# A change to a kernel

A Trainium2 kernel in raw Bass. Each change is traced through the code before it is run; then its result is given, and at the end why.

## The inputs

From the reference program:

~~~python
D_MODEL = 1024
BATCH = 1
SEQ = 256
DEPTH = 1
GRID_W = 64
CTX_LEN = 256
N_HEADS = 6
QK_NOPE_DIM = 128
QK_ROPE_DIM = 64
V_HEAD_DIM = 128
Q_LORA_RANK = 384
KV_LORA_RANK = 256
MLA_WIDTH = N_HEADS * V_HEAD_DIM
FOURIER_GROUPS = 4
FOURIER_GROUP_DIM = 64
FOURIER_WIDTH = FOURIER_GROUPS * FOURIER_GROUP_DIM
MIX_WIDTH = MLA_WIDTH + FOURIER_WIDTH
IN_PROJ_WIDTH = FOURIER_WIDTH + Q_LORA_RANK + KV_LORA_RANK + QK_ROPE_DIM
ROPE_BASE = 10000.0
Q_BLOCK = 128
N_EXPERTS = 32
TOP_K = 4
D_FF = 1024
SWIGLU_LIMIT = 7.0
SWIGLU_ALPHA = 1.702
EXPERT_BLOCK = 128
RMS_EPS = 1e-6
N_MOD = 6
D_A = D_MODEL // 2
GMLP_GROUPS = 4
GMLP_CHUNK = 128
D_B = D_MODEL // 2
CONV_WIDTH = 31
HEAD_DIM = 64
N_HEADS_2 = D_MODEL // 128
D_C = N_HEADS_2 * HEAD_DIM
MOBA_BLOCK = 256
MOBA_TOPK = 3
Q_CHUNK = 128
N_BRANCH = 3
D_BRANCH = 512
W_IN_COLS = 3 * D_A + 3 * D_B + 4 * D_C + N_BRANCH * D_MODEL
ALPHA = (2 * DEPTH) ** 0.25
BETA = (8 * DEPTH) ** -0.25
LN_EPS = 1e-5
DEPTH_3 = 2
N_MOD_3 = 9
def setup_inputs(seed=0):
    out = dict(first_inputs(seed))
    for name, value in second_inputs(seed + 1).items():
        if name != "x":
            out[name + "_2"] = value
    for name, value in third_inputs(seed + 2).items():
        if name != "x":
            out[name + "_3"] = value
    return out
def setup_inputs(seed=0):
    import zlib
    import numpy as np
    out = dict(_drawn_inputs(seed))
    spreads = {}
    factors = {'norm_ffn_post': 2.742,
     'norm_q_lat': 6.343,
     'b_gate': 8.0,
     'b_up': 8.0,
     'b_down': 8.0,
     'mod_b_3': 5.453,
     'norm_g_3': 3.539,
     'pool_scale_3': 6.277,
     'diff_lambda_3': 8.0,
     'diff_subln_g_3': 7.573}
    for name, (base, spread) in spreads.items():
        noise = np.random.default_rng([zlib.crc32(name.encode()), seed]).standard_normal(out[name].shape)
        drawn = base * np.exp(spread * noise) if base else spread * noise
        out[name] = jnp.asarray(drawn.astype(out[name].dtype))
    for name, factor in factors.items():
        out[name] = (out[name] * factor).astype(out[name].dtype)
    return out
~~~

## The kernel

This version passes the check below. Parts that the changes do not touch are left out, as marked.

~~~python
from contextlib import ExitStack, contextmanager
import concourse.bass as bass
import numpy as np
from concourse import mybir
F32 = mybir.dt.float32
F32R = mybir.dt.float32r
I32 = mybir.dt.int32
ALU = mybir.AluOpType
ACT = mybir.ActivationFunctionType
AX = mybir.AxisListType.X
P = 128
D = 1024
SEQ = 256
TT = SEQ // P
KT = D // P
RMS_EPS = 1e-6
LN_EPS = 1e-5
PIECE = 1024
H_MLA, NOPE, ROPE, VDIM = 6, 128, 64, 128
# ... lines 20 to 24 left out
SLOTS = 64
ITEMS = E + SEQ * TOPK // SLOTS
# ... lines 27 to 29 left out
LAYERS, DFF3, MODS3 = 2, 2816, 9
H3, DH3 = 8, 64
# ... lines 32 to 43 left out
class Signal:
    def __init__(self, nc, name, unit=1):
        self.sem, self.unit = nc.alloc_semaphore(name=name), unit
        self.sent, self.seen, self.turn, self.base = 0, {}, 0, 0
    def up(self):
        self.sent += self.unit
        return self.sem, self.unit
    def own(self, back=0):
        return self.sem, self.turn + (self.sent - back * self.unit)
    def next(self, eng, n=1):
        who = eng.engine
        self.seen[who] = self.seen.get(who, self.base) + n * self.unit
        return self.sem, self.turn + self.seen[who]
    def passed(self, eng, n):
        self.next(eng, n)
    def catch_up(self, eng, back=0):
        self.seen[eng.engine] = self.sent - back * self.unit
    def ahead(self, n=1):
        return self.sem, self.base + n * self.unit
@contextmanager
def turns(eng, count, *per_turn):
    with eng.Fori(0, count) as i:
        before = [(s.sent, s.seen.get(eng.engine, s.base)) for s, _ in per_turn]
# ... lines 67 to 69 left out
        for (s, n), (sent, seen) in zip(per_turn, before):
# ... lines 71 to 73 left out
            if dsent:
                s.sent += (count - 1) * n * s.unit
            if dseen:
                s.seen[eng.engine] += (count - 1) * n * s.unit
class Core:
    def __init__(self, ctx, nc, ins, out):
        self.nc, self.ins, self.out, self.ctx = nc, ins, out, ctx
        self.bank = [ctx.enter_context(nc.psum_tensor(f"bank{b}", [P, 512], F32)) for b in range(8)]
# ... lines 82 to 88 stand in the diff
        self.ones = sb("ones", [P, P])
        self.vec, n = {}, 0
        for group in VECTORS:
            for name, rows in group:
                self.vec[name] = n
# ... lines 94 to 98 left out
    def hold(self, name, shape):
        return self.ctx.enter_context(self.nc.sbuf_tensor(name, shape, F32, side="right"))
    def load_root(self, act):
        self.nc.scalar.activation(self.spare_column[:], self.ones[:, 0:1], ACT.Sqrt)
    def warm(self, pe, b, n):
        for _ in range(n):
            self.nc.tensor.matmul(self.bank[b][:, 0:P], self.ones[:], self.ones[:], start=True, stop=True)
    def clear_signals(self):
        self.nc.clear_and_free_semaphores([signal.sem for signal in self.stage_signals])
        self.stage_signals = []
# ... lines 109 to 114 left out
    def column(self, name, at=0, n=1):
        a = self.vec[name] + at
        return self.cols[:, a:a + n]
    def claim(self, pe, b):
        if self.filled[b].sent:
            pe.wait_ge(self.emptied[b].sem, self.filled[b].turn + self.filled[b].sent)
    def read(self, eng, b):
        return self.emptied[b].sem, self.filled[b].turn + self.filled[b].seen[eng.engine]
    def copied(self, pe, *banks):
# ... lines 124 to 131 stand in the diff
            signal.base, signal.seen = signal.sent, {}
        return self
    def __exit__(self, *a):
        return self.ctx.__exit__(*a)
# ... lines 136 to 142 stand in the diff
        return self.sem(name, 16)
    def block(self):
        return self.ctx.enter_context(self.nc.Block())
class RowTiles:
    def __init__(self, core, st, groups, home):
        self.core, self.tiles = core, []
        for group in groups:
            total, first = sum(r for _, r in group), core.vec[group[0][0]]
            for a in range(0, total, P):
                n = len(self.tiles)
                self.tiles.append((home[:, n, :], st.landed(f"rows{n}"), min(P, total - a), first + a, group, a))
    def sync(self, sp):
        for tile, landed, rows, _, group, a in self.tiles:
            r = 0
            if len(group) == 1:
                src = self.core.ins[group[0][0]]
                sp.dma_start(tile[0:rows, :], src[a:a + rows, :]).then_inc(*landed.up())
            else:
                for name, n in group:
                    sp.dma_start(tile[r:r + n, :], self.core.ins[name]).then_inc(*landed.up())
                    r += n
    def tensor(self, pe, b, first, end):
        at = self.tiles[first][3]
        for tile, landed, rows, column, group, _ in self.tiles[first:end]:
            pe.wait_ge(*landed.next(pe, len(group)))
            last = self.core.nc.tensor.transpose(self.core.bank[b][:, column - at:column - at + rows], tile[0:rows, :],
                                                 self.core.ident[0:rows, 0:rows])
        return last
    def columns(self, first, end):
        return self.tiles[first][3], self.tiles[end - 1][3] + self.tiles[end - 1][2]
class Constants:
    def __init__(self, core, st):
        self.core, self.nc, self.ins = core, core.nc, core.ins
        self.rows = RowTiles(core, st, VECTORS[:1], st.sb("rows", [P, 1, P]))
        self.ident_in = st.landed("ident_in")
        self.c_in = st.landed("c_in")
        self.craw = st.sb("craw", [P, len(CONDITIONS), KT])
        self.zeroed, self.conditioned = st.sem("pad_zeroed"), st.sem("conditioned")
# ... lines 181 to 188 left out
    def scalar(self, act):
        nc, core = self.nc, self.core
        act.wait_ge(*self.c_in.next(act, len(CONDITIONS)))
        act.wait_ge(*self.zeroed.next(act))
        for k in range(2):
            nc.scalar.activation(core.cpad[:, :, k], self.craw[:, k, :], ACT.Silu).then_inc(*self.conditioned.up())
        nc.scalar.activation(core.cact[:], self.craw[:, 2, :], ACT.Silu)
    def tensor(self, pe):
        self.core.claim(pe, 5)
        self.rows.tensor(pe, 5, 0, 1).then_inc(*self.core.filled[5].up())
    def vector(self, dve):
        first, end = self.rows.columns(0, 1)
        dve.wait_ge(*self.core.filled[5].next(dve))
        self.nc.vector.tensor_copy(self.core.cols[:, first:end], self.core.bank[5][:, 0:end - first])\
            .then_inc(*self.core.emptied[5].up())
def add_rows(dve, signal, c, src, dst, first=True, before=(None, None), bias=None):
    vec, half, done = dve, PIECE // 2, list(before)
    for j in range(src.shape[1]):
        for h in range(2):
# ... lines 208 to 215 left out
            sent = signal(j, h)
# ... lines 217 to 219 left out
class SideSums:
    def __init__(self, st, w, first, n_pieces, acc, n_turns, slot=None, bias=None):
        self.st, self.rows, self.acc, self.first = st, KT // 2, acc, first
        self.per_turn = n_pieces // n_turns
        self.n_pieces, self.before, self.n_turns = n_pieces, n_pieces % n_turns, n_turns
# ... lines 225 to 229 left out
        self.step = st.sem("side_step")
# ... lines 231 to 236 left out
    def gpsimd(self, pool, ready=None):
# ... lines 238 to 272 left out
class Norm:
    def __init__(self, st, x, hT, scale=None, shift=None, tag="", normalise=False, xn=None,
                 squared=False):
        self.st, self.x, self.hT, self.scale, self.shift = st, x, hT, scale, shift
        self.normalise, self.squared = normalise or scale is not None, squared
# ... lines 278 to 287 left out
    def scalar(self, act):
        self.scalar_rows(act)
        self.scalar_columns(act)
# ... lines 291 to 301 left out
        nc, core = self.st.nc, self.st.core
# ... lines 303 to 315 left out
    def vector(self, dve):
        self.vector_rows(dve)
        self.vector_columns(dve)
    def vector_rows(self, dve):
        vec = self.st.nc.vector
# ... lines 321 to 336 left out
        nc, core = self.st.nc, self.st.core
# ... lines 338 to 350 left out
    def tensor(self, pe, wait=True):
        nc, core = self.st.nc, self.st.core
# ... lines 353 to 369 left out
    def __init__(self, st, banks, row, y, junk):
        self.st, self.banks, self.row, self.y, self.junk = st, banks, row, y, junk
        self.small = st.sb("post_small", [P, 4, TT])
        self.sq = st.sb("post_sq", [P, TT, 2])
        self.squared, self.total, self.root, self.inv, self.added = [st.sem(f"post_{n}") for n in (
            "squared", "total", "root", "inv", "added")]
    def parts(self):
        for t in range(TT):
            for n in range(2):
                yield t, n, self.banks[2 * t + n], slice(n * 512, (n + 1) * 512)
    def scalar(self, act):
        core, run = self.st.core, self.st.nc.scalar.activation
# ... lines 382 to 392 left out
        core, vec, small = self.st.core, self.st.nc.vector, self.small
# ... lines 394 to 406 left out
def squares_of_x(core, act, added, banks):
    for t in range(TT):
        for n in range(2):
            act.wait_ge(*added.next(act))
            core.nc.scalar.activation(core.bank[banks[2 * t + n]][:], core.x[:, t, n * 512:(n + 1) * 512], ACT.Square,
                                      accum_out=core.sq[:, t, n:n + 1])
def mla(core):
    nc, ins = core.nc, core.ins
    tab = ins["tables"]
    with Stage(core, "mla") as st:
# ... lines 417 to 435 left out
        small_in, w_in_in = st.landed("small_in"), [st.landed(f"w_in_in{i}") for i in range(2)]
# ... lines 437 to 500 left out
            def _(pool):
                prep.gpsimd(pool)
                nc.gpsimd.memset(brows[:], 0.0).then_inc(*zeroed.up())
                nc.gpsimd.memset(wf[:], 0.0)
                nc.gpsimd.memset(sums[:], 0.0).then_inc(*sums_zeroed.up())
# ... lines 506 to 557 left out
        with Stage(core, "mla_heads") as s1:
# ... lines 559 to 590 left out
            step = s1.sem("step")
            SC = float(NOPE + ROPE) ** -0.5
# ... lines 593 to 600 left out
            def ready(eng, what):
                b, n = at[what]
                eng.wait_ge(core.filled[b].sem, n)
                return core.bank[b]
# ... lines 605 to 1092 left out
    first = j // ROWS * ROWS * P + j % ROWS
    return slice(first, first + (P - 1) * ROWS + 1, ROWS)
def route(core, item, gatesT, info, first_slot, expert_of, weights_of, n_items, ends_of, weights):
    nc, ins = core.nc, core.ins
# ... lines 1097 to 1101 left out
        w_in, b_in, small_in = st.landed("w_in"), st.landed("b_in"), st.landed("small_in")
        norm = Norm(st, core.x, core.hT, core.mod1[:, 5, :], core.mod1[:, 4, :], squared=True)
# ... lines 1104 to 1113 left out
        step, topped, exped, gated, masked, chosen, listed = [st.sem(n) for n in (
            "step", "topped", "exped", "gated", "masked", "chosen", "listed")]
        logits_copied, x_copied, xs_done = st.sem("logits_copied"), st.sem("x_copied"), st.sem("xs_done")
        by_expert = lambda a: a.rearrange("p t e -> p e t")
        block = st.block()
# ... lines 1119 to 1214 left out
            def then(op, signal=step):
                op.then_inc(*signal.up())
                dve.wait_ge(*signal.own())
# ... lines 1218 to 1289 left out
    def __init__(self, st):
        self.nc, self.ins, self.parts = st.nc, st.core.ins, KT // ROWS
        self.all = st.sb("raw", [P, 3 * self.parts * ROWS * D])
        self.raw = [self.all[:, i * ROWS * D:(i + 1) * ROWS * D].rearrange("p (k n) -> p k n", n=D)
                    for i in range(3 * self.parts)]
        self.landed = [st.sem(f"landed{i}").sem for i in range(3 * self.parts)]
    def load(self, sp, which, m, free=None):
        which = which if not isinstance(which, int) else slice(which, which + 1)
# ... lines 1298 to 1304 left out
def experts_tiled(core, item, y, gatesT, info, first_slot, expert_of, weights_of, n_items, ends_of, weights):
    nc, ins = core.nc, core.ins
    PARTS, C, HALF = KT // ROWS, 512, 64
    PIECES = 3 * PARTS
    raw, landed = weights.raw, weights.landed
    with Stage(core, "tiled") as st:
# ... lines 1311 to 1313 left out
        gate, up, sig, act_s = [st.sb(n, [P, KT * SLOTS]) for n in ("gate", "up", "sig", "act_s")]
# ... lines 1315 to 1319 left out
        LEAST = E
        items = nc.values_load(n_items[0:1, 0:1], min_val=LEAST, max_val=ITEMS)
        sem = lambda n: st.sem(n).sem
        used = [sem(f"used{i}") for i in range(PIECES)]
        g_copied, u_copied, y_copied = [sem(f"{n}_copied") for n in "guy"]
        g_turned, u_turned = sem("g_turned"), sem("u_turned")
        g_taken, u_taken, g_ready, sig_ready, act_ready = [sem(n) for n in (
            "g_taken", "u_taken", "g_ready", "sig_ready", "act_ready")]
# ... lines 1328 to 1330 left out
        own = sem("own")
        OWN = 9
        block = st.block()
# ... lines 1334 to 1372 left out
            def up(e, expert):
                after(pe, u_taken, e)
                product(expert, 1, U, lambda kt: tiles(xs)[:, kt % 4, kt // 4, :])
# ... lines 1376 to 1542 left out
    nc, ins = core.nc, core.ins
# ... lines 1544 to 1551 left out
        weights = core.experts_w
        item = FirstItem(st)
        route(core, item, gatesT, info, first_slot, expert_of, weights_of, n_items, ends_of, weights)
        core.ring = core.hold("ring", [P, 2, 4096])
        core.slot_in = [Signal(nc, f"slot_in{s}", 16) for s in range(2)]
        experts_tiled(core, item, y, gatesT, info, first_slot, expert_of, weights_of, n_items, ends_of, weights)
def second(core):
    nc, ins = core.nc, core.ins
    tab = ins["tables"]
    with Stage(core, "second") as st:
        pT = core.big
        A_U, A_V, A_G, B_VAL, B_GLU, B_G, C_Q, C_K, C_V, C_G, MERGE = range(0, 44, 4)
# ... lines 1564 to 1568 left out
        ring = core.ring
# ... lines 1570 to 1593 left out
        norm = Norm(st, core.x, core.hT)
# ... lines 1595 to 1599 left out
        SC = DH2 ** -0.5
        block = st.block()
# ... lines 1602 to 1767 left out
        def _(pool):
            side.gpsimd(pool)
            nc.gpsimd.memset(glu[:, :, 0:CONV - 1], 0.0).then_inc(*S["padded"].up())
# ... lines 1771 to 1800 left out
            run(glu[:, :, 0:SEQ], tiles(B_GLU), ACT.Square).then_inc(*S["squared"].up())
# ... lines 1802 to 1821 left out
        def _(dve):
            bank, vec, step = core.bank, nc.vector, S["step"]
            def then(op, signal=step):
                op.then_inc(*signal.up())
                dve.wait_ge(*signal.own())
# ... lines 1827 to 1946 left out
            for n in range(3):
                for q in range(4):
                    b = 4 + q
                    gate, mixed = tiles(MERGE + 8 * n + 2 * q, 2), mixedT[:, 2 * q:2 * q + 2, :]
# ... lines 1951 to 1980 left out
class FfnWeights:
    F = 256
    def __init__(self, core):
        flat = core.big[:].rearrange("p a b -> p (a b)")
        self.ins = core.ins
        self.wgu = flat[:, 0:8192].rearrange("p (s m k n) -> p s m k n", s=2, m=2, k=KT)
        self.wd = flat[:, 8192:12288].rearrange("p (s f n) -> p s f n", s=2, f=2)
        self.spare = flat[:, 12288:16384]
        self.gu_in = [Signal(core.nc, f"gu_in{s}", 16) for s in range(2)]
        self.wd_in = [Signal(core.nc, f"wd_in{s}", 16) for s in range(2)]
    @staticmethod
    def slots(layer, which):
        return (0, 1) if which == 0 else (1, 0)
    def load_gu(self, sp, layer, which, s, at):
        w_gu = self.ins["ffn_w_gu_3"][layer, which].rearrange("(k p) n -> p k n", p=P)
        for m in range(2):
            sp.dma_start(self.wgu[:, s, m], w_gu[:, :, at(m * DFF3)]).then_inc(*self.gu_in[s].up())
# ... lines 1998 to 2000 left out
    def step(self, n):
        return lambda o: slice(o + n * self.F, o + (n + 1) * self.F)
# ... lines 2003 to 2006 left out
class Seven:
    ORDER = ("p1", "p2", "p4", "p5", "p6", "p7", "p3")
    HALF = KT // 2
    def __init__(self, st, hT, turned, sums):
        self.st, self.nc, self.hT, self.t, self.s = st, st.nc, hT, turned, sums
        self.t_ready, self.summed, self.p1_ready = [st.sem(n) for n in ("t_ready", "summed", "p1_ready")]
        self.step = st.sem("seven_step")
    def vector_tokens(self, dve):
        core, half = self.st.core, self.HALF
# ... lines 2016 to 2027 left out
    def vector_weights(self, dve, w):
        half, s = self.HALF, self.s
# ... lines 2030 to 2037 left out
    def tensor(self, pe, w, first):
        core, half, t, s, hT = self.st.core, self.HALF, self.t, self.s, self.hT
        block = lambda f, r: lambda m, k: w[:, m, half * r + k, f * P:(f + 1) * P]
# ... lines 2041 to 2047 left out
        for i, name in enumerate(self.ORDER):
# ... lines 2049 to 2053 left out
            if name in sums:
                pe.wait_ge(*self.summed.next(pe, sums[name]))
            left, right = factors[name]
# ... lines 2057 to 2065 left out
    def scalar(self, act, out):
        core = self.st.core
        act.wait_ge(*core.filled[4].next(act))
        self.nc.scalar.activation(out[:, 0, :, 0:P], core.bank[4][:, 0:2 * P].rearrange("p (m n) -> p m n", m=2),
                                  ACT.Copy).then_inc(*self.p1_ready.up())
    def vector(self, dve, out, u):
        core, vec, step = self.st.core, self.nc.vector, self.step
        p = {name: core.bank[4 + i // 2][:, (i % 2) * 2 * P:(i % 2 + 1) * 2 * P].rearrange("p (m n) -> p m n", m=2)
             for i, name in enumerate(self.ORDER)}
        c11, c12, c21, c22 = out[:, 0, :, 0:P], out[:, 0, :, P:], out[:, 1, :, 0:P], out[:, 1, :, P:]
        u2, u3, u4 = [u[:, i] for i in range(3)]
# ... lines 2077 to 2079 left out
        dve.wait_ge(*self.p1_ready.next(dve))
        dve.wait_ge(*core.filled[6].next(dve))
        op(u2, c11, p["p6"]).then_inc(*step.up())
        op(c11, c11, p["p2"]).then_inc(*core.emptied[4].up())
        dve.wait_ge(*step.own())
        op(u3, u2, p["p7"]).then_inc(*core.emptied[6].up())
        op(u4, u2, p["p5"]).then_inc(*step.up())
        dve.wait_ge(*core.read(dve, 6))
        op(c22, u3, p["p5"])
        op(c21, u3, p["p4"], ALU.subtract).then_inc(*core.emptied[5].up())
        dve.wait_ge(*core.filled[7].next(dve))
        dve.wait_ge(*step.own())
        op(c12, u4, p["p3"]).then_inc(*core.emptied[7].up())
    def turn_vector(self, core):
        return [*[(core.filled[b], 2) for b in range(4, 8)], *[(core.emptied[b], 2) for b in range(4, 8)],
                (self.step, 4), (self.p1_ready, 2), (self.summed, 8)]
def ffn(core, layer, which, scale, shift, gate, beside=None, following=None, early=None, finish=()):
    nc, ins = core.nc, core.ins
    F = FfnWeights.F
    steps = DFF3 // F
# ... lines 2100 to 2106 stand in the diff
        norm = Norm(st, core.x, core.hT, scale, shift,
                    xn=weights.spare[:, 0:TT * D].rearrange("p (t n) -> p t n", t=TT), squared=True)
        sums_of_weights = st.sb("sums_of_weights", [P, 4 * KT * P])[:] if beside else core.ring[:, 0, :]
        seven = Seven(st, core.hT, weights.spare[:, TT * D:].rearrange("p (i k n) -> p i k n", i=4, n=P),
                      sums_of_weights.rearrange("p (i m k n) -> p i m k n", i=4, m=2, n=P))
        wd_used, silu_ready, act_ready, step, added = [st.sem(n) for n in (
            "wd_used", "silu_ready", "act_ready", "step", "added")]
        n_turns = (steps - 3) // 2
# ... lines 2115 to 2118 left out
        pool_row_in, raw_gate, gate_done = st.landed("pool_row_in"), st.sem("raw_gate"), st.sem("gate_done")
# ... lines 2120 to 2122 left out
        block = st.block()
# ... lines 2124 to 2135 left out
        def _(sp):
            if early:
                early(sp)
            def load(s, at, to=(layer, which), down_used=None):
                sp.wait_ge(*core.filled[7].next(sp))
                weights.load_gu(sp, *to, s, at)
                sp.wait_ge(*(down_used or wd_used.next(sp)))
# ... lines 2143 to 2152 left out
        def _(pe):
            bank = core.bank
            norm.tensor(pe, wait=False)
            def up(s, first=False):
                pe.wait_ge(*gu_in[s].next(pe, 2))
                seven.tensor(pe, wgu[:, s], first)
            def down(s, start=False, stop=False):
# ... lines 2160 to 2174 left out
            seen_by_pe = [x.seen.get(pe.engine, 0) for x in gu_in]
# ... lines 2176 to 2219 left out
        def _(act):
            norm.scalar(act)
            def silus(again=True):
                if again:
                    act.wait_ge(*act_ready.next(act))
                seven.scalar(act, gu)
                act.wait_ge(*core.emptied[7].next(act))
                nc.scalar.activation(gu[:, :, 0, :], gu[:, :, 0, :], ACT.Silu).then_inc(*silu_ready.up())
# ... lines 2228 to 2237 left out
            for i, (part, _, gate_row, own) in enumerate(finish):
# ... lines 2239 to 2242 left out
                for h in range(2):
                    act.wait_ge(*core.filled[b_of(n)].next(act))
                    nc.scalar.activation(gate_row[:, h * 512:(h + 1) * 512], core.bank[b_of(n)][:], ACT.Copy,
                                         scale=1.0 if part == 1 else 0.5).then_inc(*core.emptied[b_of(n)].up())
                    if own is not None:
                        act.wait_ge(*core.read(act, b_of(n)))
# ... lines 2249 to 2253 left out
        def _(dve):
            vec = nc.vector
            def weight_sums(s):
                dve.wait_ge(*gu_in[s].next(dve, 2))
                seven.vector_weights(dve, wgu[:, s])
            def products(s, following_sums=None, again=True):
                if again:
                    dve.wait_ge(*act_ready.own())
# ... lines 2262 to 2264 left out
                dve.wait_ge(*silu_ready.next(dve))
                vec.tensor_tensor(actT[:, s], gu[:, :, 0, :], gu[:, :, 1, :], ALU.mult).then_inc(*act_ready.up())
# ... lines 2267 to 2285 left out
            for part, to, *_ in finish:
                b = b_of(n)
                columns = core.bank[b][:].rearrange("p (j q h r) -> p q r h j", j=4, q=2, h=2)
                by_half = lambda a: a.rearrange("p (h j) -> p h j", h=2)
                dve.wait_ge(*core.filled[b].next(dve))
                vec.tensor_copy(by_half(core.mod3[:, to, 2 * part, :]), columns[:, 0, 0]).then_inc(*step.up())
                vec.scalar_tensor_tensor(by_half(core.mod3[:, to, 2 * part + 1, :]), columns[:, 1, 0], 1.0,
                                         by_half(core.column("norm_g_3", (to * 3 + part) * KT, KT)), ALU.add, ALU.mult)\
# ... lines 2294 to 2299 stand in the diff
        for n in range(2):
            b, o = banks[2 * t + n], slice(n * 512, (n + 1) * 512)
            dve.wait_ge(*core.filled[b].next(dve))
            vec.tensor_tensor(junk[:, t, o], core.bank[b][:], gate[:, o], ALU.mult).then_inc(*core.emptied[b].up())
            dve.wait_ge(*core.read(dve, b))
            vec.tensor_tensor(core.x[:, t, o], core.x[:, t, o], junk[:, t, o], ALU.add).then_inc(*added.up())
class PoolTables:
    def __init__(self, core, st):
        self.core, self.ins = core, core.ins
        G = len(WINDOWS)
        self.means, self.means_in = st.sb("pool_means", [P, TT, G, SEQ]), st.landed("means_in")
# ... lines 2311 to 2314 left out
def pool_mixer(core, tables_of_pool, scale, shift, gate):
    nc, ins = core.nc, core.ins
    G = len(WINDOWS)
    with Stage(core, "pool") as st:
# ... lines 2319 to 2322 left out
        norm = Norm(st, core.x, dT, scale, shift, squared=True)
        w_in, sums_in = st.landed("w_in"), st.landed("sums_in")
        shift_ready, added = st.sem("shift_ready"), st.sem("added")
        block = st.block()
        @block.sync
        def _(sp):
            table = lambda name, n: ins["tables"][:, AT[name]:AT[name] + n]
            sp.dma_start(mean_sums[:], table("mean_sums", G * SEQ).rearrange("p (g n) -> p g n", g=G))\
                .then_inc(*sums_in.up())
            sp.dma_start(pw[:], ins["pool_w_3"].rearrange("g (k p) n -> p g k n", p=P)).then_inc(*w_in.up())
        @block.scalar
        def _(act):
            norm.scalar_rows(act)
            squares_of_x(core, act, added, range(4))
        @block.tensor
        def _(pe):
# ... lines 2339 to 2341 left out
            pe.wait_ge(*norm.normed.next(pe, TT))
# ... lines 2343 to 2364 left out
        def _(dve):
# ... lines 2366 to 2368 left out
            for j in range(KT):
                b = 4 + j // 2
                if j % 2 == 0:
                    for i in (j, j + 1):
                        vec.tensor_scalar(shifted[:, i, :], mean_sums[:, j // 2, :], shift[:, i:i + 1], None, ALU.mult)\
                            .then_inc(*shift_ready.up())
                    dve.wait_ge(*shift_ready.own())
                    dve.wait_ge(*core.filled[b].next(dve))
                op = vec.scalar_tensor_tensor(dT[:, j, :], core.bank[b][:, j % 2 * SEQ:(j % 2 + 1) * SEQ],
                                              scale[:, j:j + 1], shifted[:, j, :], ALU.mult, ALU.add)
# ... lines 2379 to 2392 stand in the diff
        turn = st.sb("turn", [P, P])
        rot = st.sb("rot", [P, 2, SEQ])
        prob = [ring[:, 2048 + 1024 * i:3072 + 1024 * i].rearrange("p (t c n) -> p t c n", t=TT, c=2) for i in range(2)]
        probT = [ring[:, 4096 + 512 * i:4608 + 512 * i].rearrange("p (t n) -> p t n", t=TT) for i in range(2)]
        lamrow = st.sb("lamrow", [P, 4, DH3])
        lam = st.sb("lam", [P, 8])
        soft = st.sb("soft", [P, 4, H3 * TT * 2])
        ostat = st.sb("ostat", [P, 4, TT * H3])
        subln = st.sb("subln", [P, 1])
        norm = Norm(st, core.x, core.hT, scale, shift, xn=ring[:, 5120:7168].rearrange("p (t n) -> p t n", t=TT),
# ... lines 2403 to 2409 stand in the diff
        OUT, OUT_TURNED = (0, 1, 2, 7), (2, 7, 3, 4)
        def of_heads(i, first, end):
            return ostat[:, i, :].rearrange("p (t h) -> p t h", t=TT)[:, :, first:end]
        block = st.block()
        w = ins["diff_w_qkv_3"].rearrange("(k p) n -> p k n", p=P)
        @block.sync
        def _(sp):
            for i, name in enumerate(("cos3", "sin3")):
                sp.dma_start(cs[:, i, :], ins["tables"][:, AT[name]:AT[name] + SEQ]).then_inc(*small_in.up())
            sp.dma_start(turn[:], ins["tables"][:, AT["turn3"]:AT["turn3"] + P]).then_inc(*small_in.up())
# ... lines 2420 to 2426 stand in the diff
        @block.tensor
# ... lines 2428 to 2446 stand in the diff
                    last = nc.tensor.matmul(bank[TURNED][:, f * SEQ:(f + 1) * SEQ], turn[:], qk[:, 2 * h + f, :],
                                            start=True, stop=True)
                last.then_inc(*core.filled[TURNED].up())
            def value(t, n):
                core.claim(pe, VALUE)
                for k in range(KT):
                    last = nc.tensor.matmul(bank[VALUE][:], core.hT[:, k, t * P:(t + 1) * P],
# ... lines 2454 to 2615 left out
            def then(op, signal=step):
                op.then_inc(*signal.up())
                dve.wait_ge(*signal.own())
# ... lines 2619 to 2707 left out
def final_norm(core, gain, gain_in):
    nc = core.nc
    with Stage(core, "final") as st:
# ... lines 2711 to 2714 left out
        block = st.block()
        @block.sync
        def _(sp):
            for t in range(TT):
                sp.wait_ge(*done.next(sp))
                sp.dma_start(core.out[:, t, :], y[:, t, :]).then_inc(*stored.up())
            sp.wait_ge(*stored.next(sp, TT))
        @block.scalar
        def _(act):
            act.wait_ge(*total.next(act))
            nc.scalar.activation(small[:, 2:2 + TT], small[:, 0:TT], ACT.Sqrt, scale=1.0 / D).then_inc(*root.up())
# ... lines 2726 to 2737 left out
def third(core):
    w = core.ins["mod_w_3"]
    with Stage(core, "third") as st:
        core.gate3 += [st.sb(f"gate{n}", [P, D]) for n in (1, 2, 3)]
        part = lambda layer, n: (core.mod3[:, layer, 2 * n + 1, :], core.mod3[:, layer, 2 * n, :], core.gate3[n][:])
        b_row = lambda layer: core.ins["mod_b_3_row"][layer * MODS3 * D:(layer + 1) * MODS3 * D]
        with Stage(core, "pool_tables") as s1:
            tables_of_pool = PoolTables(core, s1)
            with Stage(core, "layer0") as s0:
                sums = s0.sb("sums", [P, 6 * PIECE])
                ffn(core, 0, 0, *part(0, 0), (w[0], 3, 6, sums, b_row(0)), following=(0, 1),
                    early=tables_of_pool.load,
                    finish=[(1, 0, core.gate3[1], core.ins["pool_scale_3"]), (2, 0, core.gate3[2], None)])
            pool_mixer(core, tables_of_pool, *part(0, 1))
        last_gate = core.gate3[2]
        with Stage(core, "layer1") as s0:
            sums = s0.sb("sums", [P, MODS3 * PIECE])
            core.gate3[2] = core.gate3[3]
# ... lines 2756 to 2772 stand in the diff
    with Stage(core, "store") as st:
        stored = st.landed("stored")
        block = st.block()
        @block.sync
        def _(sp):
            sp.dma_start(core.out, core.x[:]).then_inc(*stored.up())
            sp.wait_ge(*stored.next(sp))
def first(core):
    nc, ins = core.nc, core.ins
    with Stage(core, "first") as st:
        core.mod1, core.gate1 = st.sb("mod1", [P, 6, KT]), st.sb("gate1", [P, 2, D])
        core.cpad = st.sb("cpad", [P, KT, 32])
        core.experts_w = ExpertWeights(st)
# ... lines 2786 to 2789 left out
        core = Core(ctx, nc, ins, out)
# ... lines 2791 to 2800 left out
def tables():
    t = {}
    t["ident"] = np.eye(P)
    grid_w, half = 64, ROPE // 2
# ... lines 2805 to 2819 left out
    scale = 1.0 / np.sqrt(SEQ * 64)
# ... lines 2821 to 2826 left out
    first, last = [np.stack([np.clip(n + o * w // 2, 0, SEQ) for w in WINDOWS]) for o in (-1, 1)]
# ... lines 2828 to 2866 left out
    arrays, ins = {}, {}
# ... lines 2868 to 2870 left out
    for name, shape in LAYOUT.items():
# ... lines 2872 to 2884 left out
~~~

## The check

Each version is built for the chip and then run in the instruction-level simulator with its race detector on. The run must end, and the outputs must be finite and agree with the reference within bounds. A version can fail by a data race, a semaphore race, a deadlock, NaN or inf, wrong values, a read of memory that it has not written, or a refusal by the build. The simulator fills memory that was never written with NaN and refuses most reads of bytes that still belong to an earlier tile.

## Change 1, to the kernel above

~~~diff
--- before.py
+++ after.py
@@ -82,7 +82,7 @@
         self.filled = [Signal(nc, f"filled{b}") for b in range(8)]
         self.emptied = [Signal(nc, f"emptied{b}") for b in range(8)]
         sb = lambda name, shape: ctx.enter_context(nc.sbuf_tensor(name, shape, F32))
-        self.stage_signals = []
+        self.stage_signals, self.family_signals = [], {}
         self.x = sb("x", [P, TT, D])
         self.hT = sb("hT", [P, KT, SEQ])
         self.ident = sb("ident", [P, P])
@@ -124,8 +124,8 @@
         for b in banks:
             pe.wait_ge(self.emptied[b].sem, self.filled[b].turn + self.filled[b].sent)
 class Stage:
-    def __init__(self, core, name):
-        self.core, self.nc, self.name, self.ctx = core, core.nc, name, ExitStack()
+    def __init__(self, core, name, family=None):
+        self.core, self.nc, self.name, self.ctx, self.family = core, core.nc, name, ExitStack(), family
     def __enter__(self):
         self.ctx.__enter__()
         for signal in self.core.filled + self.core.emptied:
@@ -136,7 +136,13 @@
     def sb(self, name, shape, dtype=F32):
         return self.ctx.enter_context(self.nc.sbuf_tensor(f"{self.name}_{name}", shape, dtype))
     def sem(self, name, unit=1):
+        if self.family is not None and name in self.core.family_signals:
+            signal = self.core.family_signals[name]
+            signal.base, signal.seen = signal.sent, {}
+            return signal
         signal = Signal(self.nc, f"{self.name}_{name}", unit)
+        if self.family is not None:
+            self.core.family_signals[name] = signal
         self.core.stage_signals.append(signal)
         return signal
     def landed(self, name):
@@ -2100,7 +2106,7 @@
     weights = core.ffn_weights
     wgu, wd, gu_in, wd_in = weights.wgu, weights.wd, weights.gu_in, weights.wd_in
     A, B = weights.slots(layer, which)
-    with Stage(core, f"ffn{layer}{which}") as st:
+    with Stage(core, f"ffn{layer}{which}", "ffn") as st:
         actT = st.sb("actT", [P, 2, 2, SEQ])
         gu = st.sb("gu", [P, 2, 2, SEQ])
         u = st.sb("u", [P, 3, 2, P])[:] if beside else core.ring[:, 1, 0:6 * P].rearrange("p (i m n) -> p i m n", i=3, m=2)
@@ -2294,6 +2300,240 @@
                     .then_inc(*core.emptied[b].up())
                 n += 1
             residual(core, dve, gate, norm.xn, added)
+class SevenDown:
+    STRASSEN = 9
+    BANK = {"p1": 0, "p2": 1, "p3": 2, "p4": 3, "p5": 4, "p6": 5, "p7": 6}
+    OUT = (7, 0, 1, 5)
+    def __init__(self, st, act, slots, landed, of_act, of_weights, scratch):
+        self.st, self.nc, self.act, self.slots, self.landed = st, st.nc, act, slots, landed
+        self.s, self.t, self.scratch = of_act, of_weights, scratch
+        self.combined, self.used = st.sem("down_combined"), st.sem("down_used")
+        self.p1_copied, self.step = st.sem("down_p1_copied"), st.sem("down_step")
+        self.steps = act.shape[1]
+    def parts(self, n):
+        a = lambda f, t: self.act[:, n, f, t * P:(t + 1) * P]
+        b = lambda f, h: self.slots[n][:, f, h * 512:(h + 1) * 512]
+        return a, b
+    def combine(self, dve, n):
+        a, b = self.parts(n)
+        s, t = [self.s[:, n % 2, i] for i in range(4)], [self.t[:, n % 2, i] for i in range(4)]
+        op = lambda o, x, y, f=ALU.subtract: self.nc.vector.tensor_tensor(o, x, y, f)
+        def then(x):
+            x.then_inc(*self.step.up())
+            dve.wait_ge(*self.step.own())
+        if n >= 2:
+            dve.wait_ge(*self.used.next(dve))
+        op(s[2], a(0, 0), a(0, 1))
+        then(op(s[0], a(0, 1), a(1, 1), ALU.add))
+        then(op(s[1], s[0], a(0, 0)))
+        op(s[3], a(1, 0), s[1])
+        dve.wait_ge(*self.landed[n].next(dve))
+        op(t[2], b(1, 1), b(0, 1))
+        then(op(t[0], b(0, 1), b(0, 0)))
+        then(op(t[1], b(1, 1), t[0]))
+        op(t[3], t[1], b(1, 0)).then_inc(*self.combined.up())
+    def tensor(self, pe, n):
+        core, bank = self.st.core, self.st.core.bank
+        a, b = self.parts(n)
+        s, t = [self.s[:, n % 2, i] for i in range(4)], [self.t[:, n % 2, i] for i in range(4)]
+        pe.wait_ge(*self.landed[n].next(pe))
+        for name, left, right in (("p1", a(0, 0), b(0, 0)), ("p2", a(1, 0), b(1, 0)), ("p6", s[1], t[1]),
+                                  ("p7", s[2], t[2]), ("p5", s[0], t[0]), ("p4", a(1, 1), t[3]), ("p3", s[3], b(1, 1))):
+            if name == "p6":
+                pe.wait_ge(*self.combined.next(pe))
+            at = self.BANK[name]
+            if n == 0:
+                core.claim(pe, at)
+            last = self.nc.tensor.matmul(bank[at][:], left, right, start=n == 0, stop=n == self.STRASSEN - 1)
+            if n == self.STRASSEN - 1:
+                last.then_inc(*core.filled[at].up())
+        if n < self.STRASSEN - 1:
+            last.then_inc(*self.used.up())
+    def tensor_rest(self, pe):
+        core = self.st.core
+        rest = range(self.STRASSEN, self.steps)
+        for n in rest:
+            pe.wait_ge(*self.landed[n].next(pe))
+        for i, at in enumerate(self.OUT):
+            t, h = i // 2, i % 2
+            core.claim(pe, at)
+            for n in rest:
+                a, b = self.parts(n)
+                for f in range(2):
+                    last = self.nc.tensor.matmul(core.bank[at][:], a(f, t), b(f, h), start=n == rest[0] and f == 0,
+                                                 stop=n == rest[-1] and f == 1)
+            last.then_inc(*core.filled[at].up())
+    def scalar(self, act):
+        core = self.st.core
+        act.wait_ge(*core.filled[self.BANK["p1"]].next(act))
+        self.nc.scalar.activation(self.scratch[:, 0, :], core.bank[self.BANK["p1"]][:], ACT.Copy)\
+            .then_inc(*core.emptied[self.BANK["p1"]].up())
+    def vector(self, dve, gate):
+        core, vec = self.st.core, self.nc.vector
+        p = {name: core.bank[b][:] for name, b in self.BANK.items()}
+        e1, u2, u3, u4, c11, c12, c21, c22 = [self.scratch[:, i, :] for i in range(8)]
+        def op(o, x, name, f=ALU.add, free=False):
+            x = vec.tensor_tensor(o, x, p[name], f)
+            x.then_inc(*(core.emptied[self.BANK[name]] if free else self.step).up())
+        def ready(name):
+            dve.wait_ge(*core.filled[self.BANK[name]].next(dve))
+        core.filled[self.BANK["p1"]].passed(dve, 1)
+        dve.wait_ge(*core.emptied[self.BANK["p1"]].ahead(2))
+        ready("p2")
+        op(c11, e1, "p2", free=True)
+        ready("p6")
+        op(u2, e1, "p6", free=True)
+        ready("p7")
+        dve.wait_ge(*core.read(dve, self.BANK["p6"]))
+        op(u3, u2, "p7", free=True)
+        ready("p5")
+        op(u4, u2, "p5")
+        dve.wait_ge(*core.read(dve, self.BANK["p7"]))
+        op(c22, u3, "p5", free=True)
+        ready("p4")
+        op(c21, u3, "p4", ALU.subtract, free=True)
+        ready("p3")
+        dve.wait_ge(*self.step.own())
+        op(c12, u4, "p3", free=True)
+        dve.wait_ge(*core.read(dve, self.BANK["p3"]))
+        for i, c in enumerate((c11, c12, c21, c22)):
+            vec.tensor_tensor(c, c, gate[:, i % 2 * 512:(i % 2 + 1) * 512], ALU.mult).then_inc(*self.step.up())
+        for i, c in enumerate((c11, c12, c21, c22)):
+            t, o = i // 2, slice(i % 2 * 512, (i % 2 + 1) * 512)
+            dve.wait_ge(*self.step.own(3) if i == 0 else self.step.own())
+            vec.tensor_tensor(core.x[:, t, o], core.x[:, t, o], c, ALU.add).then_inc(*self.step.up())
+        dve.wait_ge(*self.step.own())
+def ffn_late(core, layer, which, scale, shift, gate, early):
+    nc, ins = core.nc, core.ins
+    F = FfnWeights.F
+    steps = DFF3 // F
+    weights = core.ffn_weights
+    wgu, wd, gu_in = weights.wgu, weights.wd, weights.gu_in
+    A, B = weights.slots(layer, which)
+    with Stage(core, f"ffn{layer}{which}", "ffn") as st:
+        act_all = st.sb("act", [P, steps, 2, SEQ])
+        gu = st.sb("gu", [P, 2, 2, SEQ])
+        of_weights = st.sb("of_weights", [P, 2, 4, 512])
+        ring = core.ring[:].rearrange("p s n -> p (s n)")
+        u = ring[:, 4096:4096 + 6 * P].rearrange("p (i m n) -> p i m n", i=3, m=2)
+        of_act = ring[:, 4864:4864 + 8 * P].rearrange("p (s i n) -> p s i n", s=2, i=4)
+        norm = Norm(st, core.x, core.hT, scale, shift,
+                    xn=weights.spare[:, 0:TT * D].rearrange("p (t n) -> p t n", t=TT), squared=True)
+        seven = Seven(st, core.hT, weights.spare[:, TT * D:].rearrange("p (i k n) -> p i k n", i=4, n=P),
+                      core.ring[:, 0, :].rearrange("p (i m k n) -> p i m k n", i=4, m=2, n=P))
+        half = lambda s, i: wgu[:, s].rearrange("p m k n -> p (m k n)")[:, i * 2048:(i + 1) * 2048]\
+            .rearrange("p (f n) -> p f n", f=2)
+        in_spare = lambda i: weights.spare[:, i * 2048:(i + 1) * 2048].rearrange("p (f n) -> p f n", f=2)
+        homes = [wd[:, A], wd[:, B], in_spare(0), half(B, 0), half(B, 1), half(A, 0), half(A, 1), wd[:, A], wd[:, B],
+                 in_spare(0), in_spare(1)]
+        wd_in = [weights.wd_in[A], weights.wd_in[B], *[st.landed(f"wd_in{n}") for n in (2, 3, 4, 5, 6)]]
+        wd_in += [wd_in[0], wd_in[1], wd_in[2], st.landed("wd_in10")]
+        down = SevenDown(st, act_all, homes, wd_in, of_act, of_weights,
+                         core.ring[:, 0, :].rearrange("p (i n) -> p i n", n=512))
+        silu_ready, act_ready, added = [st.sem(n) for n in ("silu_ready", "act_ready", "added")]
+        n_turns = (steps - 3) // 2
+        block = st.block()
+        @block.sync
+        def _(sp):
+            early(sp)
+            def load_gu(s, at):
+                sp.wait_ge(*core.filled[7].next(sp))
+                weights.load_gu(sp, layer, which, s, at)
+            def load_down(n):
+                sp.dma_start(homes[n], ins["ffn_w_down_3"][layer, which][n * F:(n + 1) * F, :]
+                             .rearrange("(f p) n -> p f n", p=P)).then_inc(*wd_in[n].up())
+            sp.wait_ge(*core.filled[3].ahead(1))
+            load_down(2)
+            with turns(sp, n_turns, *[(x, 2) for x in gu_in], (core.filled[7], 2)) as i:
+                for n, s in enumerate((A, B)):
+                    load_gu(s, lambda o: bass.ds(i * (2 * F) + (2 * F + n * F + o), F))
+            load_gu(A, weights.step(steps - 1))
+            for n in (3, 5):
+                sp.wait_ge(*core.filled[7].next(sp))
+                load_down(n)
+                load_down(n + 1)
+            load_down(10)
+            for n in (7, 8, 9):
+                sp.wait_ge(*down.used.next(sp))
+                load_down(n)
+        @block.tensor
+        def _(pe):
+            norm.tensor(pe, wait=False)
+            def up(s, first=False):
+                pe.wait_ge(*gu_in[s].next(pe, 2))
+                seven.tensor(pe, wgu[:, s], first)
+            seen_by_pe = [x.seen.get(pe.engine, 0) for x in gu_in]
+            down_seen_by_pe = [x.seen.get(pe.engine, 0) for x in weights.wd_in]
+            up(A, True)
+            up(B)
+            with turns(pe, n_turns, *[(x, 2) for x in gu_in], *[(core.filled[b], 2) for b in range(4, 8)],
+                       (seven.summed, 8)):
+                up(A)
+                up(B)
+            up(A)
+            for n in range(SevenDown.STRASSEN):
+                pe.wait_ge(*act_ready.next(pe))
+                down.tensor(pe, n)
+            pe.wait_ge(*act_ready.next(pe, steps - SevenDown.STRASSEN))
+            down.tensor_rest(pe)
+            core.copied(pe, 6)
+            core.warm(pe, 6, 9)
+            for x, count in zip(gu_in, seen_by_pe):
+                x.seen[nc.vector.engine] = count
+            for x, count in zip(weights.wd_in, down_seen_by_pe):
+                x.seen[nc.vector.engine] = count
+        @block.scalar
+        def _(act):
+            norm.scalar(act)
+            def silus(again=True):
+                if again:
+                    act.wait_ge(*act_ready.next(act))
+                seven.scalar(act, gu)
+                act.wait_ge(*core.emptied[7].next(act))
+                nc.scalar.activation(gu[:, :, 0, :], gu[:, :, 0, :], ACT.Silu).then_inc(*silu_ready.up())
+            silus(False)
+            silus()
+            with turns(act, n_turns, (core.filled[4], 2), (core.emptied[7], 2), (silu_ready, 2), (act_ready, 2),
+                       (seven.p1_ready, 2)):
+                silus()
+                silus()
+            silus()
+            down.scalar(act)
+            core.load_root(act)
+            for b in (5, 7):
+                core.filled[b].passed(act, 1)
+            squares_of_x(core, act, added, SevenDown.OUT)
+        @block.vector
+        def _(dve):
+            vec = nc.vector
+            def weight_sums(s):
+                dve.wait_ge(*gu_in[s].next(dve, 2))
+                seven.vector_weights(dve, wgu[:, s])
+            def products(out, following_sums=None, again=True):
+                if again:
+                    dve.wait_ge(*act_ready.own())
+                seven.vector(dve, gu, u)
+                if following_sums is not None:
+                    weight_sums(following_sums)
+                dve.wait_ge(*silu_ready.next(dve))
+                vec.tensor_tensor(out, gu[:, :, 0, :], gu[:, :, 1, :], ALU.mult).then_inc(*act_ready.up())
+            norm.vector(dve)
+            seven.vector_tokens(dve)
+            weight_sums(A)
+            products(act_all[:, 0], B, False)
+            products(act_all[:, 1], A)
+            pairs = act_all[:].rearrange("p s f n -> p (s f) n")
+            with turns(dve, n_turns, *seven.turn_vector(core), *[(x, 2) for x in gu_in], (silu_ready, 2),
+                       (act_ready, 2)) as i:
+                for n, other in enumerate((B, A)):
+                    products(pairs[:, bass.ds(i * 4 + (4 + 2 * n), 2), :], other)
+            down.combine(dve, 0)
+            products(act_all[:, steps - 1])
+            for n in range(1, SevenDown.STRASSEN):
+                down.combine(dve, n)
+            down.vector(dve, gate)
+            residual(core, dve, gate, core.hT[:].rearrange("p k n -> p (k n)").rearrange("p (t n) -> p t n", t=TT), added,
+                     SevenDown.OUT)
 def residual(core, dve, gate, junk, added, banks=range(4)):
     vec = core.nc.vector
     for t in range(TT):
@@ -2379,14 +2619,15 @@
                 if j % 2:
                     op.then_inc(*core.emptied[b].up())
             residual(core, dve, gate, norm.xn, added)
-def diff_attention(core, wqk, qk_in, scale, shift, gate):
+def diff_attention(core, first_qk, qk_in, scale, shift, gate):
     nc, ins = core.nc, core.ins
     SC = DH3 ** -0.5
     with Stage(core, "diff") as st:
         wv = core.big[:].rearrange("p a b -> p (a b)")[:, 0:8192].rearrange("p (k n) -> p k n", k=KT)
         ring = core.ring[:].rearrange("p s n -> p (s n)")
-        w_o = wqk[:, 0:4, :].rearrange("p a b -> p (a b)").rearrange("p (k n) -> p k n", n=D)
-        junk = wqk[:, 4, :].rearrange("p (t n) -> p t n", t=TT)
+        wqk = [first_qk, st.sb("second_qk", [P, KT, 2, 512])]
+        w_o = first_qk[:].rearrange("p k i n -> p (k i n)").rearrange("p (k n) -> p k n", n=D)
+        junk = wqk[1][:, 0:2].rearrange("p k i n -> p (k i) n").rearrange("p (t h) n -> p t (h n)", t=TT)
         qk = core.ffn_weights.spare.rearrange("p (f n) -> p f n", n=SEQ)
         v = ring[:, 0:2048].rearrange("p (t n) -> p t n", t=TT)
         cs = st.sb("cs", [P, 2, SEQ])
@@ -2403,7 +2644,7 @@
                     squared=True)
         o = norm.xn
         oT = core.hT
-        v_in, o_in, small_in = [st.landed(n) for n in ("v_in", "o_in", "small_in")]
+        v_in, o_in, small_in, second_in = [st.landed(n) for n in ("v_in", "o_in", "small_in", "second_in")]
         S = {n: st.sem(n) for n in ("turned", "lam_sum", "lam_exp", "neg_top", "prob_ready", "o_taken", "o_sq",
                                        "o_mean", "o_root", "o_ready", "step", "added", "exped")}
         TURNED, SCORE, PROB, HEAD, VALUE = 2, 3, 5, 6, 7
@@ -2420,7 +2661,9 @@
             sp.dma_start(lamrow[:].rearrange("p a b -> p (a b)"), ins["diff_lambda_3"].partition_broadcast(P))\
                 .then_inc(*small_in.up())
             sp.dma_start(wv, w[:, :, 2 * D:]).then_inc(*v_in.up())
-            sp.wait_ge(*core.filled[1].ahead(1 + H3 // 2))
+            for i in range(2):
+                sp.dma_start(wqk[1][:, :, i, :], w[:, :, i * D + 512:(i + 1) * D]).then_inc(*second_in.up())
+            sp.wait_ge(*core.filled[1].ahead(1 + H3 // 4))
             sp.dma_start(w_o, ins["diff_w_o_3"].rearrange("(k p) n -> p k n", p=P)).then_inc(*o_in.up())
             sp.wait_ge(*core.filled[VALUE].ahead(2 * TT))
             core.ffn_weights.first_steps(sp, 1, 1)
@@ -2428,19 +2671,21 @@
         def _(pe):
             bank = core.bank
             norm.tensor(pe, wait=False)
-            pe.wait_ge(*qk_in.next(pe))
-            pe.wait_ge(*small_in.next(pe, 4))
+            pe.wait_ge(*qk_in.next(pe, 2))
             def project(h):
                 core.claim(pe, h % 2)
+                if h == H3 // 2:
+                    pe.wait_ge(*second_in.next(pe, 2))
                 for f in range(2):
                     for k in range(KT):
-                        a = (f * KT + h) * P
                         if h == f == 0 and k % 2 == 0:
                             core.copied(pe, k // 2)
-                        last = nc.tensor.matmul(bank[h % 2][:, f * SEQ:(f + 1) * SEQ], wqk[:, k, a:a + P],
+                        last = nc.tensor.matmul(bank[h % 2][:, f * SEQ:(f + 1) * SEQ], wqk[h // 4][:, k, f, h % 4 * P:(h % 4 + 1) * P],
                                                 core.hT[:, k, :], start=k == 0, stop=k == KT - 1)
                 last.then_inc(*core.filled[h % 2].up())
             def turned(h):
+                if h == 0:
+                    pe.wait_ge(*small_in.next(pe, 4))
                 core.copied(pe, h % 2)
                 core.claim(pe, TURNED)
                 for f in range(2):
@@ -2756,17 +3001,18 @@
             ffn(core, 0, 1, *part(0, 2)[0:2], last_gate[:], (w[1], 0, MODS3, sums, b_row(1)), following=(1, 0),
                 finish=[(n, 1, core.gate3[n], None) for n in range(3)])
         with Stage(core, "diff_weights") as s0:
-            wqk = s0.sb("wqk", [P, KT, 2 * D])
+            first_qk = s0.sb("first_qk", [P, KT, 2, 512])
             qk_in = s0.landed("qk_in")
             def load_qk(sp):
-                sp.dma_start(wqk[:], core.ins["diff_w_qkv_3"].rearrange("(k p) n -> p k n", p=P)[:, :, 0:2 * D])\
-                    .then_inc(*qk_in.up())
-            ffn(core, 1, 0, *part(1, 0), early=load_qk)
-            diff_attention(core, wqk, qk_in, *part(1, 1))
+                for i in range(2):
+                    sp.dma_start(first_qk[:, :, i, :], core.ins["diff_w_qkv_3"].rearrange("(k p) n -> p k n", p=P)
+                                 [:, :, i * D:i * D + 512]).then_inc(*qk_in.up())
+            ffn_late(core, 1, 0, *part(1, 0), early=load_qk)
+            diff_attention(core, first_qk, qk_in, *part(1, 1))
         gain, gain_in = st.sb("final_gain", [P, D]), st.landed("final_gain_in")
         def load_gain(sp):
             sp.dma_start(gain[:], core.ins["final_g_3"].partition_broadcast(P)).then_inc(*gain_in.up())
-        ffn(core, 1, 1, *part(1, 2), early=load_gain)
+        ffn_late(core, 1, 1, *part(1, 2), early=load_gain)
         final_norm(core, gain, gain_in)
 def store(core):
     nc = core.nc
~~~

### Trace

1. Hunks in order.
   - `Core` gains `family_signals`. `Stage` gains `family`, and `Stage.sem` returns a stored signal with `base = sent` and an empty `seen`. `ffn` joins family "ffn".
   - `SevenDown` is new: banks 0 to 6 for products, then 7, 0, 1, 5; scratch in ring half 0.
   - `ffn_late` is new: `act` 22528 B, `gu` 4096 B, `of_weights` 16384 B, and eleven down-weight homes in `big`.
   - `diff_attention` splits `wqk` into `first_qk` and `second_qk`, with `second_in`, a new `ahead` count, a moved `small_in` wait and new `junk` and `w_o` views.
   - `third` loads `first_qk` by two DMAs and calls `ffn_late` twice.

2. Family signals: can a second stage wait on a stale value? `next` starts at `base`, `ahead` adds `base`, `own` uses the running `sent`, and `turns` reads `seen.get(..., s.base)`. This needs `sent` to equal the real count. `seven_step`: two visible increments per `vector`, 4 per turn, listed as 4. `act_ready` is 2, `silu_ready` 2, `p1_ready` 2. `down_used` ends at 8, and the second run starts from 8. The counts agree where printed; the loop lists of old `ffn` are left out. `clear_signals` leaves the dictionary alone, but its callers are left out.

3. Gate/up stream: 2816/256 = 11 steps, `n_turns` = 4. SP's nine `filled[7]` waits in `load_gu` admit steps 2 to 10; step 2 needs step 0, step 10 needs step 8. The tenth wait (step 9, slot B free) admits homes 3 and 4; the eleventh (step 10) admits 5, 6 and 10. `ORDER` puts p3 alone and last in bank 7, so that fill follows every read of the slot and of the turned tokens in `in_spare(1)`. DVE sums were consumed before that fill.

4. Home 2 overlaps `xn`. `filled[3].ahead(1)` waits for the norm's bank 3 fill. The norm body is left out; `copied(pe, k // 2)` in the attention matches transposes spread over banks 0 to 3.

5. Reloads: home 7 reuses home 0 after `used` 1, 8 reuses 1 after 2, 9 reuses 2 after 3. `used` n sits on p3, after PE waited `combined` n, so DVE has also read the slot. PE takes wd slot A for n = 0 and 7, B for 1 and 8, `wd_in2` for 2 and 9. DVE never consumed `wd_in` before; its count is set from `down_seen_by_pe` before its block is traced. A second DMA on one semaphore starts only after the first was consumed.

6. Does `combine` overwrite operands under PE? At n = 2 it waits for `used` 1, at n = 8 for 7; buffers alternate by n % 2. Each chained read follows `then`. `combine(0)` reads act step 0, whose completion earlier `act_ready.own()` waits cover; for n = 8 the wait in the last `products` covers step 9. `of_act` is ring 4864:5888, `u` 4096:4864 and sums 0:4096: disjoint.

7. Algebra. With A11, A12, A21, A22 = a(0,0), a(1,0), a(0,1), a(1,1): S1 = A21+A22, S2 = S1-A11, S3 = A11-A21, S4 = A12-S2. T1 = B12-B11, T2 = B22-T1, T3 = B22-B12, T4 = T2-B21. The products are A11B11, A12B21, S4B22, A22T4, S1T1, S2T2, S3T3. C11 = P1+P2, C12 = P1+P6+P5+P3, C21 = P1+P6+P7-P4, C22 = P1+P6+P7+P5. Signs are right, and the sum over n = 0 to 8 is linear.

8. PSUM: each product owns a whole bank, so `start` at n = 0 clears no neighbour's bits; the Trainium skill's PSUM page puts that clearing at bank and quadrant granularity. Output is 512 fp32, one bank. Claims at n = 0: banks 0 to 3 freed by the norm, 4 to 6 by step 10. For the rest, bank 0 is freed by the ACT copy, 1 by c11, 5 by u2, 7 by step 10. Every product bank is emptied exactly once. Warm-up on bank 6 follows `copied(pe, 6)`.

9. Counts in `SevenDown.vector`: DVE on bank 1 moves 1, 2, then 3 in `residual`; bank 0 likewise through `passed`; banks 5 and 7 end at 13 and 12. `emptied[0].ahead(2)` is norm plus ACT. ACT's `filled[0].next(act)` must be the second fill, which needs ACT at 1 after `norm.scalar`; `scalar_columns` is left out. DVE's count after the norm is vouched for by old `residual`, but no printed line shows ACT's. This stays open without evidence of failure.

10. DVE chains: u3 waits for u2 through `read(5)`, c22 for u3 through `read(6)`, c12 for u4 through `step.own()`. Multiplications follow `read(2)`. The first add uses `own(3)`, later ones `own()`. Junk in `hT` is free, since PE finished step 10. ACT squares write OUT banks only after `added`.

11. Dynamic output: `pairs` index 4+4i+2n, length 2; i = 0 gives steps 2 and 3, i = 3 gives 8 and 9. Step 10 is written directly. PE consumes 9 + 2 = 11 `act_ready`.

12. Deadlock check: PE n = 0 needs `combined` 1, issued before `products(last)`, which needs only PE's earlier ups. SP issues homes 3 to 6 and 10 before waiting on `used`. No cycle.

13. Attention: `first_qk` holds heads 0 to 3 for q and k, `second_qk` 4 to 7; index `h // 4`, `h % 4` matches. `ahead(1 + 2)` on bank 1 is the norm plus heads 1 and 3, so the first half is finished on in-order PE. `second_in` is waited at h = 4. `junk` is 4 x 512 = 2 x 1024 inside `second_qk`, under the same all-projections-done need as the old row 4. `turn` is first read in `turned(0)`, after its wait.

14. Space: the attention's two halves equal old `wqk`, 65536 B. In `ffn_late` at layer 1, 32768+22528+4096+16384 = 75776 B, against 65536+4096+4096 = 73728 B: 2048 B more. Visible persistent buffers (x, hT, ident, ones, big, ring, four gates) are 132096 B, giving 207872 B of about 208 KiB, with about 5,000 B for `cols`, `mod3` and small tiles. The full total cannot be formed; the small tiles seen are well below that.

15. No printed line yields a fault. The riskiest access is ACT's read of bank 0 in `down.scalar`; its line `act.wait_ge(*core.filled[self.BANK["p1"]].next(act))` closes it provided the norm counted its fill for ACT. Space is the second risk. The forecast is a pass.

Verdict before the run: it passes the check (chance of passing: 75 in 100).

### Result

The version passed the check. It also gave the right result on a Trainium2 chip.

## Why change 1 passed

A near version deadlocked:

~~~text
DeadlockException: Deadlock detected!
simulate(): machine quiescent with 21 timeline(s) still parked — deadlock:
  core 0 I-6468: parked on SemWait { wait: SyncWait { sync_type: semaphore, id: 166, ant_name: Some("ffn10_down_used"), wait_mode: sem_ge_imm, wait_value: Some(1), wait_reg: None }, receive_overhead_ns: 0 }
  core 0 I-6874: parked on SemWait { wait: SyncWait { sync_type: semaphore, id: 165, ant_name: Some("ffn10_down_combined"), wait_mode: sem_ge_imm, wait_value: Some(1), wait_reg: None }, receive_overhead_ns: 12 }
[cut]
~~~

From that version to this one:

~~~diff
--- before.py
+++ after.py
@@ -2464,4 +2464,5 @@
                 seven.tensor(pe, wgu[:, s], first)
             seen_by_pe = [x.seen.get(pe.engine, 0) for x in gu_in]
+            down_seen_by_pe = [x.seen.get(pe.engine, 0) for x in weights.wd_in]
             up(A, True)
             up(B)
@@ -2480,6 +2481,6 @@
             for x, count in zip(gu_in, seen_by_pe):
                 x.seen[nc.vector.engine] = count
-            for x in weights.wd_in:
-                x.seen[nc.vector.engine] = x.seen[pe.engine] - 16
+            for x, count in zip(weights.wd_in, down_seen_by_pe):
+                x.seen[nc.vector.engine] = count
         @block.scalar
         def _(act):
~~~

The change most easily breaks in the vector engine's count on the two persistent `weights.wd_in` semaphores. `homes` uses `wd[:, A]` for steps 0 and 7 and `wd[:, B]` for steps 1 and 8, so the tensor block advances each count by 32. If c is the count at entry, `combine` for steps 0 and 1 must wait for c + 16. The block saves c in `down_seen_by_pe` before any `next` and writes it back under `nc.vector.engine`, so `dve.wait_ge(*self.landed[n].next(dve))` yields c + 16 first and c + 32 for the reload.

The near version wrote `x.seen[pe.engine] - 16`, which is c + 16, so `combine(0)` asked for c + 32, the landing of step 7. That load sits behind `sp.wait_ge(*down.used.next(sp))`; `used` comes after the step-0 products, which need `combined`. The message shows `ffn10_down_used` and `ffn10_down_combined` both parked at 1. The vector wait that closes the ring is likely in the cut part.

The deciding rule comes from the code: each engine's first wait must name the first landing that was not yet consumed at entry. The reload is ordered too, because `used` 1 implies that both engines consumed the first landing.

The trace in hindsight. The forecast was right. Step 5 decided it: "its count is set from down_seen_by_pe before its block is traced", the exact line in which the near version differs. Step 12 found no cycle and leaned on step 5 without naming the `landed` wait. Recounted: nine, tenth and eleventh `filled[7]` waits, 8 `down_used` increments, bank counts 13 and 12, 75776 B against 73728 B, 207872 B of about 208 KiB. Steps 2, 4, 9 and 14 rested on left-out lines: the old `ffn` loop lists and the callers of `clear_signals`, the norm's bank 3 fill, ACT's count on bank 0, and the small tiles. The pass settles that the build found space and that this run met no fault at the others. Step 15 ranked the bank 0 read above the landing count, which was the nearer danger.

To carry over. When a change makes one engine consume a persistent DMA semaphore more than once in a stage and then copies its count to another engine, check that the copied value is the count at entry, and compute the second engine's first wait from it.
